# A change to a kernel

A Trainium2 kernel in Tile for eight cores. Each change is traced through the code before it is run; then its result is given, and at the end why.

## The inputs

From the reference program:

~~~python
D_MODEL = 1024
BATCH = 1
SEQ = 2048
DEPTH = 1
CHUNK = 64
D_MIX = D_MODEL
HEAD_DIM = 64
SB_HEADS = D_MIX // 2 // HEAD_DIM
SB_WIDTH = SB_HEADS * HEAD_DIM
SC_GROUPS = D_MIX // 4 // HEAD_DIM
SC_WIDTH = SC_GROUPS * HEAD_DIM
SG_HEADS = D_MIX // 4 // HEAD_DIM
SG_WIDTH = SG_HEADS * HEAD_DIM
SB_BLOCK = 128
SC_KERNEL = 3
SG_CHUNK = 128
D_FF = 4 * D_MODEL
PROJ_WIDTH = 3 * SB_WIDTH + 3 * SC_WIDTH + 2 * SG_WIDTH
N_MOD = 6
EPS = 1e-6
kernel_name = "hybrid_sb_conv_gmlp_adaln_trunk"
_drawn_inputs = setup_float32
def setup_float32(seed: int = 0) -> dict:
    key = jax.random.key(0)
    ks = jax.random.split(key, 16)
    f32 = jnp.float32
    L = DEPTH
    x = jax.random.normal(ks[0], (BATCH, SEQ, D_MODEL), f32)
    c = jax.random.normal(ks[1], (BATCH, D_MODEL), f32)
    ada_w = jax.random.normal(ks[2], (L, D_MODEL, N_MOD * D_MODEL), f32) * D_MODEL ** -0.5
    ada_b = jax.random.normal(ks[3], (L, N_MOD * D_MODEL), f32) * 0.02
    norm_mix_g = 1.0 + 0.02 * jax.random.normal(ks[4], (L, D_MODEL), f32)
    norm_mlp_g = 1.0 + 0.02 * jax.random.normal(ks[5], (L, D_MODEL), f32)
    w_in = jax.random.normal(ks[6], (L, D_MODEL, PROJ_WIDTH), f32) * D_MODEL ** -0.5
    conv_w = jax.random.normal(ks[7], (L, SC_KERNEL, SC_WIDTH), f32) * SC_KERNEL ** -0.5
    conv_b = jax.random.normal(ks[8], (L, SC_WIDTH), f32) * 0.02
    gmlp_norm_g = 1.0 + 0.02 * jax.random.normal(ks[9], (L, SG_WIDTH), f32)
    spatial_w = jax.random.normal(ks[10], (L, SG_HEADS, SG_CHUNK, SG_CHUNK), f32) * SG_CHUNK ** -0.5
    spatial_b = 1.0 + 0.1 * jax.random.normal(ks[11], (L, SG_HEADS, SG_CHUNK), f32)
    w_out = jax.random.normal(ks[12], (L, D_MIX, D_MODEL), f32) * D_MIX ** -0.5
    mlp_w1 = jax.random.normal(ks[13], (L, D_MODEL, D_FF), f32) * D_MODEL ** -0.5
    mlp_w2 = jax.random.normal(ks[14], (L, D_FF, D_MODEL), f32) * D_FF ** -0.5
    final_norm_g = 1.0 + 0.02 * jax.random.normal(ks[15], (D_MODEL,), f32)
    return {"x": x, "c": c, "ada_w": ada_w, "ada_b": ada_b,
            "norm_mix_g": norm_mix_g, "norm_mlp_g": norm_mlp_g, "w_in": w_in,
            "conv_w": conv_w, "conv_b": conv_b, "gmlp_norm_g": gmlp_norm_g,
            "spatial_w": spatial_w, "spatial_b": spatial_b, "w_out": w_out,
            "mlp_w1": mlp_w1, "mlp_w2": mlp_w2, "final_norm_g": final_norm_g}
def setup_float32(seed=0):
    import zlib
    import numpy as np
    out = dict(_drawn_inputs(seed))
    spreads = {}
    factors = {'norm_mix_g': 3.079,
     'norm_mlp_g': 13.314,
     'conv_b': 38.488,
     'gmlp_norm_g': 60.015,
     'spatial_b': 10.259,
     'final_norm_g': 7.772}
    for name, (base, spread) in spreads.items():
        noise = np.random.default_rng([zlib.crc32(name.encode()), seed]).standard_normal(out[name].shape)
        drawn = base * np.exp(spread * noise) if base else spread * noise
        out[name] = __import__('jax').numpy.asarray(drawn.astype(out[name].dtype))
    for name, factor in factors.items():
        out[name] = (out[name] * factor).astype(out[name].dtype)
    return out
def setup_inputs():
    return {k: jnp.asarray(v).astype(jnp.bfloat16) for k, v in setup_float32(0).items()}
~~~

## The kernel

This version passes the check below. Parts that the changes do not touch are left out, as marked.

~~~python
import ml_dtypes
import numpy as np
import concourse.bass as bass
import concourse.tile as tile
from concourse import mybir
ACT = mybir.ActivationFunctionType
ALU = mybir.AluOpType
BF = mybir.dt.bfloat16
F32 = mybir.dt.float32
ds = bass.ds
EPS = 1e-6
def input_shard_spec():
    return {}
def _nosync(tc, later, earlier):
    tc.add_manual_dep(
        later.ins,
        earlier.ins.name,
        mybir.DependencyInfo(mybir.DependencyClass.NoSync, mybir.DependencyReason.DATA),
        reason="order",
    )
def kernel(tc, ins, outs):
    nc = tc.nc
    out = outs[0]
    pid = nc.sync.partition_id()
    groups = [list(range(8))]
    bf = ml_dtypes.bfloat16
    cst = np.zeros((128, 3, 128), dtype=bf)
# ... lines 28 to 32 left out
    flag = np.ones((8, 1), dtype=np.float32)
    flag[0, 0] = 0.0
    flag_d = nc.inline_tensor(flag, name="flagf")
    sel = np.zeros((8, 4 * 128), dtype=bf)
    for i, r in enumerate((0, 1, 6, 7)):
        sel[r, i * 128:(i + 1) * 128] = 1.0
    sel_d = nc.inline_tensor(sel, name="selbf")
    id8_d = nc.inline_tensor(np.eye(8, dtype=np.float32), name="id8f")
    x_in = ins["x"]
    ada_w = ins["ada_w"]
    with (
        tc.sbuf_pool(name="keep", bufs=1) as keep,
        tc.sbuf_pool(name="work", bufs=2) as work,
# ... lines 46 to 52 stand in the diff
            return keep.tile(shape, dtype, name=name)
        _wk_n = [0]
        def wk(shape, dtype, tag, bufs=2):
            _wk_n[0] += 1
            return work.tile(shape, dtype, name=f"{tag}{_wk_n[0]}", tag=tag, bufs=bufs)
        ph_state = {"marker": None, "ops": []}
        def phase(set_name):
            mk = nc.scalar.preload_act_table_set(set_name)
            for o in ph_state["ops"]:
                _nosync(tc, mk, o)
            if ph_state["marker"] is not None:
                _nosync(tc, mk, ph_state["marker"])
            ph_state["marker"], ph_state["ops"] = mk, []
        def act(*a, **kw):
            i_ = nc.scalar.activation(*a, **kw)
            _nosync(tc, i_, ph_state["marker"])
            ph_state["ops"].append(i_)
            return i_
        LNEXP, SIG, GELU = "natural_log_exp_and_others", "sigmoid_and_others", "gelu_apprx_tanh_and_others"
        phase(LNEXP)
        mod1 = k1([8, 256], F32, "mod1")
        mod2 = k1([8, 512], F32, "mod2")
        rk = keep.tile([128, 8192], BF, name="rk", tag="R")
        recv = rk[:, 0:6144].rearrange("p (r w f) -> p r w f", r=8, w=3)
        mixr = [k1([128, 8, 128], BF, f"mixr{h}") for h in range(2)]
        def slot(tag, shape, dtype, name):
            return keep.tile(shape, dtype, name=name, tag=tag)
        cT = k1([128, 8], BF, "cT")
        nc.sync.dma_start(cT[:], ins["c"][0, :].rearrange("(k p) -> p k", p=128))
        early = slot("E", [128, 8, 1024], BF, "early")
        wa1 = early[:, 0:2, :].rearrange("p a b -> p (a b)").rearrange("p (k n) -> p k n", k=8)
        send = early[0:64, 2:8, :].rearrange("p a b -> p (a b)").rearrange("p (s w f) -> p s w f", s=8, w=3)
        nc.sync.dma_start(
            wa1, ada_w[0, :, ds(pid * 256, 256)].rearrange("(k p) n -> p k n", p=128)
        )
        xt = [k1([128, 1024], BF, f"x{h}") for h in range(2)]
        for h in range(2):
            nc.sync.dma_start(xt[h][:], x_in[0, ds(pid * 128 + 1024 * h, 128), :])
# ... lines 91 to 98 stand in the diff
        nc.sync.dma_start(xh[2:4, :], x_in[0, ds(pid * 128 + 1022, 2), :])
        vec = k1([32, 128], BF, "vec")
        nc.gpsimd.memset(vec[:], 0.0)
        nc.sync.dma_start(vec[0:8, :], ins["norm_mix_g"][0, :].rearrange("(k p) -> k p", p=128))
        nc.sync.dma_start(vec[8:16, :], ins["norm_mlp_g"][0, :].rearrange("(k p) -> k p", p=128))
        nc.sync.dma_start(vec[16:22, :], ins["conv_w"][0, :, :].rearrange("a (k p) -> (a k) p", p=128))
        nc.sync.dma_start(vec[22:24, :], ins["conv_b"][0, :].rearrange("(k p) -> k p", p=128))
# ... lines 106 to 132 stand in the diff
        gated.append(nc.sync.dma_start(ngB[:], ins["gmlp_norm_g"][0:1, :].partition_broadcast(128)))
        spw = k1([128, 4, 128], BF, "spw")
        gated.append(nc.sync.dma_start(spw[:], ins["spatial_w"][0, :, :, :].rearrange("h t s -> t h s")))
        gated2 = []
        selt = k1([8, 512], BF, "selt")
        gated.append(nc.sync.dma_start(selt[:], sel_d[:, :]))
        w2e = slot("W2", [128, 8192], BF, "w2e")
        wa2 = w2e[:, 0:4096].rearrange("p (k n) -> p k n", k=8)
        vTs = w2e[:, 4096:6144].rearrange("p (a b c) -> p a b c", a=2, b=2)
        gated2.append(nc.sync.dma_start(
            wa2, ada_w[0, :, ds(pid * 512 + 2048, 512)].rearrange("(k p) n -> p k n", p=128)
        ))
        ab2 = w2e[0:1, 6144:6656]
        gated2.append(nc.sync.dma_start(ab2, ins["ada_b"][:, ds(pid * 512 + 2048, 512)]))
        w_out = slot("WO", [128, 8, 1024], BF, "w_out")
        w_out_src = ins["w_out"][0, :, :].rearrange("(k p) n -> p k n", p=128)
        w1_src = ins["mlp_w1"][0, :, :].rearrange("(k p) n -> p k n", p=128)
        w2_src = ins["mlp_w2"][0, :, :].rearrange("(k p) n -> p k n", p=128)
        def load(dst, src, pieces=4):
            st = 8 // pieces
            return [nc.sync.dma_start(dst[:, st * j:st * j + st, :], src[:, st * j:st * j + st, :]) for j in range(pieces)]
# ... lines 154 to 162 stand in the diff
        nc.vector.memset(lnb[:], 2.0 ** -46)
        nc.gpsimd.memset(recv[64:128], 0.0)
        def sync_dep(later, earlier):
            tc.add_manual_dep(
                later.ins, earlier.ins.name,
                mybir.DependencyInfo(mybir.DependencyClass.Sync, mybir.DependencyReason.DATA), reason="gate",
            )
        with tc.collective(
            replica_groups=groups,
            shared_outs=[mod1[:], mod2[:], rk[:, 0:6144], mixr[0][:], mixr[1][:]],
            sems=5,
        ) as cc:
            sems = cc.sems
            ec = wk([128, 8], F32, "ec", 1)
            act(ec[:], cT[:], ACT.Exp, scale=-1.0)
            nc.vector.tensor_scalar(ec[:], ec[:], 1.0, None, ALU.add)
            rc = wk([128, 8], F32, "rc", 1)
            nc.vector.reciprocal(rc[:], ec[:])
            ca = k1([128, 8], BF, "ca")
            nc.vector.tensor_tensor(ca[:], cT[:], rc[:], ALU.mult)
            pm = ps([1, 256], tag="z", bufs=2)
            for k in range(8):
                nc.tensor.matmul(pm[:], ca[:, k:k + 1], wa1[:, k, :], start=k == 0, stop=k == 7)
            ms1 = wk([1, 256], F32, "m")
            nc.vector.tensor_tensor(ms1[:], pm[:], ab1[:], ALU.add)
            inc = cc.remote_dma_broadcast_einops(mod1[:], ms1[:], remote_sem=sems[0], repeat="R p f -> S (R p) f")
            cc.wait_inc(sems[0], inc, acquire=[mod1[:]])
            pv = ps([128, 32], BF, tag="z", bufs=2)
            nc.tensor.transpose(pv[:], vec[:], ident[0:32, 0:32])
            vT = k1([128, 32], F32, "vT")
            nc.vector.tensor_copy(vT[:], pv[:])
            def rstd_of(src, n, p, scale, junk, after=None):
                ss_ = wk([128, 1], F32, "ss")
                i_ = nc.scalar.activation(junk, src, ACT.Square, accum_out=ss_[0:p])
                if after is not None:
                    _nosync(tc, i_, after)
                lg = wk([128, 1], F32, "lg")
                act(lg[0:p], ss_[0:p], ACT.Ln, bias=epsb[0:p], scale=scale)
                r = wk([128, 1], F32, "rstd", 4)
# ... lines 202 to 221 stand in the diff
                                 start=True, stop=True, is_transpose=True)
            mT = k1([128, 8, 2], F32, "mT")
            gate1 = nc.vector.tensor_copy(mT[:], pt[:].rearrange("p j r -> p r j"))
            for g_ in gated:
                sync_dep(g_, gate1)
            mTf = mT[:].rearrange("p r j -> p (r j)")
            shT = mTf[:, 0:8]
            aT = k1([128, 8], F32, "aT")
            nc.vector.scalar_tensor_tensor(aT[:], mTf[:, 8:16], 1.0, vT[:, 0:8], ALU.add, ALU.mult)
            hT = slot("T4", [128, 8, 260], BF, "hT")
# ... lines 232 to 244 stand in the diff
                    pq = ps2([128, 2, 256])
                    for j in range(2):
                        c0 = which * 512 + (2 * mm + j) * 128
                        for k in range(8):
                            nc.tensor.matmul(
                                pq[:, j, :], win(k, c0, 128),
                                hT[:, k, 0:256],
                                start=k == 0, stop=k == 7,
                            )
                    for half in range(2):
                        dst = send[:, 4 * mm + half:4 * mm + half + 3:2, which, :]
                        src = pq[64 * half:64 * half + 64, :, :]
                        if half:
                            nc.vector.tensor_copy(dst, src)
                        else:
                            nc.scalar.copy(dst, src)
            inc = cc.remote_dma_broadcast_einops(
                recv[0:64].rearrange("p r w f -> p r (w f)"),
                send.rearrange("p s w f -> p s (w f)"),
# ... lines 264 to 269 stand in the diff
            kS = rk[:, 6144:8192].rearrange("p (a b c) -> p a b c", a=2, b=2)
            nc.gpsimd.memset(kS[64:128], 0.0)
            nc.gpsimd.memset(vTs[64:128], 0.0)
            gate2 = None
            ks_ops = []
            for half in range(2):
                for w_, dstt in ((1, kS), (2, vTs)):
                    for par in range(2):
                        src = recv[0:64, :, w_, 128 * half + par:128 * half + 128:2]
                        d_ = dstt[0:64, par, half, :].rearrange("p (r i) -> p r i", r=8)
                        i_ = (nc.vector.tensor_copy if w_ == 1 else nc.gpsimd.tensor_copy)(d_, src)
                        if w_ == 1:
                            ks_ops.append(i_)
                        if gate2 is None:
                            gate2 = i_
            for g_ in gated2:
                sync_dep(g_, gate2)
            def keys(t_, b, par):
                return t_[:, par, b // 4, 128 * (b % 4):128 * (b % 4) + 128]
            spT = k1([128, 4, 128], BF, "spT")
# ... lines 290 to 331 stand in the diff
                for par in range(2):
                    nc.tensor.matmul(p_[:, par, :], keys(vTs, b, par), ident[:, 0:64], start=b % 4 == 0 and par == 0,
                                     stop=True, skip_group_check=True)
            for j in range(2):
                nc.scalar.copy(vS[:, 4 * j:4 * j + 4, 0, :], pvS[j][:, :, 0, :])
                nc.vector.tensor_copy(vS[:, 4 * j:4 * j + 4, 1, :], pvS[j][:, :, 1, :])
            late = slot("E", [128, 4096], F32, "late")
            osend_t = [slot("OS", [64, 8, 128], BF, "osend0"), None]
            ring_t = slot("RB", [128, 6, 2, 512], F32, "ring")
            ring = [ring_t[:, i] for i in range(6)] + [
                late[:, 2048 + 1024 * i:3072 + 1024 * i].rearrange("p (a b) -> p a b", a=2) for i in range(2)
# ... lines 343 to 355 stand in the diff
                    ring_n[0] += 1
# ... lines 357 to 368 stand in the diff
                                compare_op=ALU.is_gt, fill=float(par), base=-par, channel_multiplier=-2,
                            )
                    tiles[c, b] = (bt, t0)
                phase(LNEXP)
                lgs = {}
                def stay(c, b):
# ... lines 375 to 381 stand in the diff
                    stay(*o_)
                for n_, (c, b) in enumerate(order):
                    bt, t0 = tiles[c, b]
                    if n_ + 2 < len(order):
                        stay(*order[n_ + 2])
# ... lines 387 to 408 stand in the diff
                            nc.tensor.matmul(
                                oP[:, tb, :], w[:, par, 128 * tb:128 * tb + 128], vS[:, b, par, :],
                                start=top and tb == 2 and par == 0, stop=True, skip_group_check=True,
                            )
# ... lines 413 to 419 stand in the diff
                        nc.scalar.copy(osend[:, s0:s0 + 4:2, :], p_[0:64])
                        nc.vector.tensor_copy(osend[:, s0 + 1:s0 + 4:2, :], p_[64:128])
            def send_half(half):
                inc = cc.remote_dma_broadcast_einops(
                    mixr[half][0:64], osend_t[half][:], remote_sem=sems[3 + half], rearrange="R p S f -> S p R f",
# ... lines 425 to 436 stand in the diff
            sgT = k1([128, 2, 256], BF, "sgT")
            for h in range(2):
# ... lines 439 to 445 stand in the diff
                sg = wk([128, 256], BF, "sg", 1)
                for hd in range(4):
# ... lines 448 to 466 stand in the diff
            m2T = k1([128, 8, 4], F32, "m2T")
            nc.vector.tensor_copy(m2T[:], pt2[:].rearrange("p j r -> p r j"))
            m2f = m2T[:].rearrange("p r j -> p (r j)")
# ... lines 470 to 475 stand in the diff
                sync_dep(g_, gate3)
            x1 = [late[:, 0:1024], late[:, 1024:2048]]
            hidA = slot("H", [128, 32, 128], BF, "hidA")
            hids = [hidA[:], late[:, 2048:4096].bitcast(BF).rearrange("p (a b) -> p a b", a=32)]
            h2t = slot("T4", [128, 2, 8, 130], BF, "h2t")
# ... lines 481 to 487 stand in the diff
                            lhs = mixr[half][:, 2 * k, :]
                        elif k < 6:
# ... lines 490 to 496 stand in the diff
            def mix_b(half):
                xr = x1[half]
                xm = wk([128, 1024], BF, "xn")
# ... lines 500 to 506 stand in the diff
                    if k % 2:
                        nc.vector.tensor_scalar(h2[:, k, :], p_[:, k], a2[:, k:k + 1], sh2[:, k:k + 1], ALU.mult, ALU.add)
                    else:
                        nc.scalar.activation(h2[:, k, :], p_[:, k], ACT.Identity, bias=sh2[:, k:k + 1], scale=a2[:, k:k + 1])
                return h2
            def mlp1(half, h2, f0, f1, alloc):
                hid = hids[half]
                for f4 in range(f0, f1):
                    ph = alloc([128, 4, 128])
                    for j in range(4):
                        f = 4 * f4 + j
                        for k in range(8):
                            nc.tensor.matmul(ph[:, j, :], w1[f // 8][:, k, 128 * (f % 8):128 * (f % 8) + 128], h2[:, k, :],
                                             start=k == 0, stop=k == 7)
                    rl = wk([128, 4, 128], BF, "rl")
                    nc.scalar.activation(rl[:], ph[:], ACT.Relu)
                    nc.vector.tensor_tensor(hid[:, 4 * f4:4 * f4 + 4, :], rl[:], rl[:], ALU.mult)
            pms = {}
            def mlp2(half, n, f0, f1):
                if f0 == 0:
                    pms[half, n] = ps([128, 512], tag="cP", bufs=2)
                for f in range(f0, f1):
                    nc.tensor.matmul(pms[half, n][:], hids[half][:, f, :], w2[f // 8][:, f % 8, 512 * n:512 * n + 512],
                                     start=f == 0, stop=f == 31)
            def mlp_end(half, n):
                xr = x1[half]
                sl = slice(512 * n, 512 * n + 512)
                tmp = wk([128, 512], F32, "m")
                nc.vector.tensor_tensor(tmp[:], pms[half, n][:], gB[1][:, sl], ALU.mult)
                nc.vector.tensor_tensor(xr[:, sl], xr[:, sl], tmp[:], ALU.add)
# ... lines 537 to 547 stand in the diff
                mlp2(0, n, 0, 8)
            mix_a(1)
            h2b = mix_b(1)
            fgB = slot("GM", [128, 1024], BF, "fgB")
            nc.sync.dma_start(fgB[:], ins["final_norm_g"][:].unsqueeze(0).partition_broadcast(128))
            RB2 = slot("RB", [128, 8, 1536], BF, "rb2")
            w1[3] = RB2[:, :, 0:1024]
            load(w1[3], w1_src[:, :, 3072:4096])
            w2[1] = slot("WO", [128, 8, 1024], BF, "w2_1")
            w2[2] = slot("R", [128, 8, 1024], BF, "w2_2")
            load(w2[2], w2_src[:, 16:24, :])
            load(w2[1], w2_src[:, 8:16, :])
# ... lines 560 to 566 stand in the diff
            w2[3] = slot("W0", [128, 8, 1024], BF, "w2_3")
            load(w2[3], w2_src[:, 24:32, :])
        fos = [wk([128, 1024], BF, "xn") for h in range(2)]
        fins = [slot("W1", [128, 8, 1024], BF, "finA"), slot("W2", [128, 8, 1024], BF, "finB")]
        with tc.collective(replica_groups=groups, shared_outs=[fins[0][:], fins[1][:]], sems=2) as cc:
            for half in range(2):
                if half == 0:
# ... lines 574 to 577 left out
                else:
                    sss = []
                    for n in range(2):
                        mlp2(1, n, 0, 32)
                        sss.append(mlp_end(1, n))
                st = wk([128, 1], F32, "ss")
                nc.vector.tensor_tensor(st[:], sss[0][:], sss[1][:], ALU.add)
                lg = wk([128, 1], F32, "lg")
# ... lines 586 to 590 left out
                inc = cc.remote_dma_broadcast_einops(fins[half][:], fo[:], remote_sem=cc.sems[half], repeat="R p f -> S p R f")
                cc.wait_inc(cc.sems[half], inc, acquire=[fins[half][:]])
# ... lines 593 to 595 left out
~~~

## The check

Each version is built for the chip and then run in the instruction-level simulator with its race detector on. The run must end, and the outputs must be finite and agree with the reference within bounds. A version can fail by a data race, a semaphore race, a deadlock, NaN or inf, wrong values, a read of memory that it has not written, or a refusal by the build. The simulator fills memory that was never written with NaN and refuses most reads of bytes that still belong to an earlier tile. Tile gives a tile its slot at its first write; tiles of one tag take their slots in the order in which the code first writes them, while other ready work may be reordered; a deadlock over slots is found when the kernel is built.

## Change 1, to the kernel above

~~~diff
--- before.py
+++ after.py
@@ -46,7 +46,7 @@
         tc.psum_pool(name="psum", bufs=1) as psum,
     ):
         _ps_n = [0]
-        def ps(shape, dtype=F32, tag="ps", bufs=5):
+        def ps(shape, dtype=F32, tag="ps", bufs=2):
             _ps_n[0] += 1
             return psum.tile(shape, dtype, name=f"{tag}{_ps_n[0]}", tag=tag, bufs=bufs)
         def k1(shape, dtype, name):
@@ -91,8 +91,23 @@
         c_bf = k1([128, 3, 128], BF, "c_bf")
         nc.sync.dma_start(c_bf[:].rearrange("p a b -> p (a b)"), cst_d[:, :])
         ident, tri, comp = c_bf[:, 0, :], c_bf[:, 1, :], c_bf[:, 2, :]
+        w_qk = slot("S0", [128, 8, 1024], BF, "w_qk")
+        w_v = slot("RB", [128, 8, 1536], BF, "w_v")
+        w_g = slot("H", [128, 8, 512], BF, "w_g")
+        w_cv = slot("W1", [128, 8, 1024], BF, "w_cv")
+        def win(k, c0, n):
+            if c0 < 1024:
+                return w_qk[:, k, c0:c0 + n]
+            if c0 < 1536:
+                return w_v[:, k, c0 - 1024:c0 - 1024 + n]
+            if c0 < 2304:
+                return w_cv[:, k, c0 - 1536:c0 - 1536 + n]
+            return w_g[:, k, c0 - 2304:c0 - 2304 + n]
+        w_in_src = ins["w_in"][0, :, :].rearrange("(k p) n -> p k n", p=128)
         ab1 = wk([1, 256], BF, "t_")
         nc.sync.dma_start(ab1[:], ins["ada_b"][:, ds(pid * 256, 256)])
+        for j in range(2):
+            nc.sync.dma_start(w_qk[:, 4 * j:4 * j + 4, 0:512], w_in_src[:, 4 * j:4 * j + 4, 0:512])
         xh = wk([4, 1024], BF, "w")
         x_pair = x_in[0, :, :].rearrange("(a two) d -> a two d", two=2)
         nc.sync.dma_start(xh[0:2, :], x_pair[ds((pid * 64 + 1023) & 1023, 1), :, :].rearrange("o two d -> (o two) d"))
@@ -106,27 +121,11 @@
         nc.sync.dma_start(vec[24:28, :], ins["spatial_b"][0, :, :])
         id8 = k1([8, 8], F32, "id8")
         nc.sync.dma_start(id8[:], id8_d[:, :])
-        w_qk = slot("S0", [128, 8, 1024], BF, "w_qk")
-        w_rb = slot("RB", [128, 8, 1536], BF, "w_rb")
-        w_b = slot("H", [128, 8, 512], BF, "w_b")
-        def win(k, c0, n):
-            if c0 < 1024:
-                return w_qk[:, k, c0:c0 + n]
-            if c0 < 1536:
-                return w_rb[:, k, c0 - 1024:c0 - 1024 + n]
-            if c0 < 1792:
-                return w_b[:, k, c0 - 1536:c0 - 1536 + n]
-            if c0 < 2304:
-                return w_rb[:, k, c0 - 1792 + 1024:c0 - 1792 + 1024 + n]
-            return w_rb[:, k, c0 - 2304 + 512:c0 - 2304 + 512 + n]
-        w_in_src = ins["w_in"][0, :, :].rearrange("(k p) n -> p k n", p=128)
-        nc.sync.dma_start(w_qk[:, :, 0:512], w_in_src[:, :, 0:512])
         gated = []
         gated.append(nc.sync.dma_start(w_qk[:, :, 512:1024], w_in_src[:, :, 512:1024]))
-        gated.append(nc.sync.dma_start(w_rb[:, :, 0:512], w_in_src[:, :, 1024:1536]))
-        gated.append(nc.sync.dma_start(w_rb[:, :, 512:1024], w_in_src[:, :, 2304:2816]))
-        gated.append(nc.sync.dma_start(w_rb[:, :, 1024:1536], w_in_src[:, :, 1792:2304]))
-        gated.append(nc.sync.dma_start(w_b[:, :, 0:256], w_in_src[:, :, 1536:1792]))
+        gated.append(nc.sync.dma_start(w_v[:, :, 0:512], w_in_src[:, :, 1024:1536]))
+        gated.append(nc.sync.dma_start(w_g[:], w_in_src[:, :, 2304:2816]))
+        gated.append(nc.sync.dma_start(w_cv[:, :, 0:768], w_in_src[:, :, 1536:2304]))
         flg = k1([128, 1], F32, "flg")
         gated.append(nc.sync.dma_start(flg[:], flag_d[ds(pid, 1), :].partition_broadcast(128)))
         ngB = k1([128, 256], BF, "ngB")
@@ -154,9 +153,8 @@
         w1 = [None] * 4
         w2 = [None] * 4
         gated2 += load(w_out, w_out_src)
-        for i in range(2):
-            w1[i] = slot(f"W{i}", [128, 8, 1024], BF, f"w1_{i}")
-            gated2 += load(w1[i], w1_src[:, :, 1024 * i:1024 * (i + 1)])
+        w1[0] = slot("W0", [128, 8, 1024], BF, "w1_0")
+        gated2 += load(w1[0], w1_src[:, :, 0:1024])
         epsb = k1([128, 1], F32, "epsb")
         nc.vector.memset(epsb[:], EPS)
         lnb = k1([128, 1], F32, "lnb")
@@ -202,20 +200,28 @@
                 act(r[0:p], lg[0:p], ACT.Exp, scale=-0.5)
                 return r
             xn = [wk([128, 1024], BF, "xn") for h in range(2)]
+            ss2 = wk([128, 2], F32, "ss2", 1)
+            nc.scalar.activation(xn[0][:], xt[0][:], ACT.Square, accum_out=ss2[:, 0:1])
+            nc.vector.tensor_tensor_reduce(
+                out=xn[1][:], in0=xt[1][:], in1=xt[1][:], op0=ALU.mult, op1=ALU.add,
+                scale=1.0, scalar=0.0, accum_out=ss2[:, 1:2],
+            )
+            lg2 = wk([128, 2], F32, "lg2", 1)
+            act(lg2[:], ss2[:], ACT.Ln, bias=epsb[:], scale=1.0 / 1024)
+            r2 = wk([128, 2], F32, "r2", 1)
+            act(r2[:], lg2[:], ACT.Exp, scale=-0.5)
             for h in range(2):
-                r = rstd_of(xt[h][:], 1024, 128, 1.0 / 1024, xn[h][:])
-                nc.vector.tensor_scalar(xn[h][:], xt[h][:], r[:], None, ALU.mult)
+                nc.vector.tensor_scalar(xn[h][:], xt[h][:], r2[:, h:h + 1], None, ALU.mult)
+            pts = []
+            for k in range(8):
+                if k % 3 == 0:
+                    pts.append(ps([128, 3, 256], BF, tag=("ps", "ps", "oP")[k // 3]))
+                pk = pts[-1][:, k % 3]
+                nc.tensor.transpose(pk[:, 0:128], xn[0][:, 128 * k:128 * (k + 1)], ident)
+                nc.tensor.transpose(pk[:, 128:256], xn[1][:, 128 * k:128 * (k + 1)], ident)
             xnh = wk([4, 1024], BF, "w")
             r = rstd_of(xh[:], 1024, 4, 1.0 / 1024, xnh[:])
             nc.vector.tensor_scalar(xnh[:], xh[:], r[0:4], None, ALU.mult)
-            pts = []
-            for k in range(8):
-                if k % 3 == 0:
-                    pts.append(ps([128, 3, 260], BF, bufs=3))
-                pk = pts[-1][:, k % 3]
-                nc.tensor.transpose(pk[:, 0:128], xn[0][:, 128 * k:128 * (k + 1)], ident)
-                nc.tensor.transpose(pk[:, 128:256], xn[1][:, 128 * k:128 * (k + 1)], ident)
-                nc.tensor.transpose(pk[:, 256:260], xnh[0:4, 128 * k:128 * (k + 1)], ident[0:4, 0:4])
             pt = ps([128, 2, 8], F32, tag="cP", bufs=2)
             for j in range(2):
                 nc.tensor.matmul(pt[:, j, :], mod1[:, 128 * j:128 * (j + 1)], id8[:],
@@ -232,13 +238,13 @@
             for k in range(8):
                 pk = pts[k // 3][:, k % 3]
                 if k % 2:
-                    nc.vector.tensor_scalar(hT[:, k, :], pk, aT[:, k:k + 1], shT[:, k:k + 1], ALU.mult, ALU.add)
+                    nc.vector.tensor_scalar(hT[:, k, 0:256], pk, aT[:, k:k + 1], shT[:, k:k + 1], ALU.mult, ALU.add)
                 else:
-                    nc.scalar.activation(hT[:, k, :], pk, ACT.Identity, bias=shT[:, k:k + 1], scale=aT[:, k:k + 1])
+                    nc.scalar.activation(hT[:, k, 0:256], pk, ACT.Identity, bias=shT[:, k:k + 1], scale=aT[:, k:k + 1])
             _alt = [0]
             def ps2(shape, dtype=F32):
                 _alt[0] += 1
-                t_ = (("ps", 3), ("z", 2), ("ps", 3), ("cP", 2), ("z", 2), ("ps", 3), ("cP", 2))[_alt[0] % 7]
+                t_ = (("ps", 2), ("z", 2), ("cP", 2), ("oP", 2))[_alt[0] % 4]
                 return ps(shape, dtype, tag=t_[0], bufs=t_[1])
             for which in range(3):
                 for mm in range(2):
@@ -264,6 +270,11 @@
                 remote_sem=sems[1], rearrange="R p S f -> S p R f",
             )
             cc.wait_inc(sems[1], inc, acquire=[rk[:, 0:6144]])
+            ph4 = ps([128, 8, 4], BF)
+            for k in range(8):
+                nc.tensor.transpose(ph4[:, k], xnh[0:4, 128 * k:128 * (k + 1)], ident[0:4, 0:4])
+            for k in range(8):
+                nc.vector.tensor_scalar(hT[:, k, 256:260], ph4[:, k], aT[:, k:k + 1], shT[:, k:k + 1], ALU.mult, ALU.add)
             nc.vector.tensor_scalar(hT[:, :, 256:258], hT[:, :, 256:258], flg[:], None, ALU.mult)
             vS = k1([128, 8, 2, 64], BF, "vS")
             qT = recv[:, :, 0, :]
@@ -290,42 +301,13 @@
             guv = []
             phase(GELU)
             for h in range(2):
-                pg = ps([128, 512], bufs=3)
+                pg = ps([128, 512], bufs=2)
                 for k in range(8):
                     nc.tensor.matmul(pg[:], hT[:, k, 128 * h:128 * h + 128], win(k, 2304, 512),
                                      start=k == 0, stop=k == 7)
                 g = k1([128, 512], BF, f"guv{h}")
                 act(g[:], pg[:], ACT.Gelu_apprx_tanh)
                 guv.append(g)
-            convT = k1([128, 2, 256], BF, "convT")
-            for cc_ in range(2):
-                pb, pc, phh = ps([128, 260], bufs=3), ps([128, 260], bufs=3), ps([128, 260], bufs=3)
-                for t_, base in ((pc, 1792), (phh, 2048), (pb, 1536)):
-                    c0 = base + 128 * cc_
-                    for k in range(8):
-                        nc.tensor.matmul(t_[:], win(k, c0, 128), hT[:, k, :], start=k == 0, stop=k == 7)
-                csb = wk([128, 260], F32, "m")
-                nc.scalar.copy(csb[:], pc[:])
-                u = wk([128, 2, 130], F32, "m")
-                u_op = nc.vector.tensor_tensor(u[:, :, 2:130], phh[:, 0:256].rearrange("p (a b) -> p a b", a=2),
-                                        csb[:, 0:256].rearrange("p (a b) -> p a b", a=2), ALU.mult)
-                for o_ in ks_ops:
-                    _nosync(tc, u_op, o_)
-                nc.vector.tensor_tensor(u[:, :, 0:2], phh[:, 256:260].rearrange("p (a b) -> p a b", a=2),
-                                        csb[:, 256:260].rearrange("p (a b) -> p a b", a=2), ALU.mult)
-                y = wk([128, 2, 128], F32, "yc", 1)
-                nc.vector.tensor_scalar(y[:], u[:, :, 2:130], vT[:, 20 + cc_:21 + cc_], vT[:, 22 + cc_:23 + cc_], ALU.mult, ALU.add)
-                nc.vector.scalar_tensor_tensor(y[:], u[:, :, 1:129], vT[:, 18 + cc_:19 + cc_], y[:], ALU.mult, ALU.add)
-                nc.vector.scalar_tensor_tensor(y[:], u[:, :, 0:128], vT[:, 16 + cc_:17 + cc_], y[:], ALU.mult, ALU.add)
-                nc.vector.tensor_tensor(
-                    convT[:, cc_, :].rearrange("p (a b) -> p a b", a=2),
-                    pb[:, 0:256].rearrange("p (a b) -> p a b", a=2), y[:], ALU.mult,
-                )
-            p_ = ps([128, 4, 128], BF, bufs=3)
-            for h in range(4):
-                nc.tensor.transpose(p_[:, h], spw[:, h, :], ident)
-            nc.vector.tensor_copy(spT[:], p_[:])
-            nc.vector.memset(spT[64:128, :, 0:64], 0.0)
             pvS = [ps([128, 4, 2, 64], tag="cP", bufs=2), ps([128, 4, 2, 64], tag="cP", bufs=2)]
             for b in range(8):
                 p_ = pvS[b // 4][:, b % 4]
@@ -343,13 +325,13 @@
             ]
             ring_n = [0]
             att = {}
-            def attention(half, chunks):
-                phase(SIG)
+            acc = {}
+            def attention(half, order):
                 if half and osend_t[1] is None:
                     osend_t[1] = slot("OS", [64, 8, 128], BF, "osend1")
                 osend = osend_t[half]
                 tiles = {}
-                order = [(c, b) for c in chunks for b in range(2 * c + 1, -1, -1)]
+                phase(SIG)
                 for c, b in order:
                     t0 = 256 if b == 2 * c + 1 else 0
                     bt = ring[ring_n[0] % 8]
@@ -357,12 +339,12 @@
                     for par in range(2):
                         z = ps([128, 512], tag="z", bufs=2)
                         r0 = 4 * (c % 2) + t0 // 128
-                        nc.tensor.matmul(
+                        att["last_z"] = nc.tensor.matmul(
                             z[:, t0:512], keys(kS, b, par),
                             qT[:, r0:4 * (c % 2) + 4, 128 * half:128 * half + 128],
                             start=True, stop=True,
                         )
-                        act(bt[:, par, t0:512], z[:, t0:512], ACT.Sigmoid, scale=-0.125 if par else 0.125)
+                        att["last_sig"] = act(bt[:, par, t0:512], z[:, t0:512], ACT.Sigmoid, scale=-0.125 if par else 0.125)
                         if b >= 2 * c:
                             att["last_sel"] = nc.gpsimd.affine_select(
                                 bt[:, par, t0:t0 + 256], bt[:, par, t0:t0 + 256], pattern=[[1, 256]],
@@ -375,7 +357,7 @@
                     bt, t0 = tiles[c, b]
                     m = wk([128, 512], F32, "m")
                     nc.vector.scalar_tensor_tensor(m[:, t0:], bt[:, 0, t0:], 1.0, bt[:, 1, t0:], ALU.subtract, ALU.mult)
-                    lg = wk([128, 512], BF, "lgm", 4)
+                    lg = wk([128, 512], BF, "lgm", 3)
                     att["last_ln"] = act(lg[:, t0:], m[:, t0:], ACT.Ln, bias=lnb[:], scale=-1.0)
                     lgs[c, b] = lg
                 for o_ in order[:2]:
@@ -387,22 +369,20 @@
                     lg = lgs[c, b]
                     top = b == 2 * c + 1
                     if top:
-                        cP = ps([128, 512], tag="cP", bufs=2)
-                        oP = ps([128, 4, 64], tag="oP", bufs=1)
-                        tiles[c] = (cP, oP)
-                    cP, oP = tiles[c]
-                    b16 = wk([128, 3, 512], BF, "b16")
-                    nc.gpsimd.tensor_copy(b16[:, 0:2, t0:], bt[:, :, t0:])
-                    nc.gpsimd.tensor_scalar(b16[:, 2, t0:], bt[:, 1, t0:], -1.0, 1.0, ALU.mult, ALU.add)
+                        acc[c] = (ps([128, 512], tag="cP", bufs=2), ps([128, 4, 64], tag="oP", bufs=2))
+                    cP, oP = acc[c]
+                    b16 = wk([128, 2, 512], BF, "b16", 3)
+                    nc.gpsimd.tensor_copy(b16[:, 0, t0:], bt[:, 0, t0:])
+                    nc.gpsimd.tensor_scalar(b16[:, 1, t0:], bt[:, 1, t0:], -1.0, 1.0, ALU.mult, ALU.add)
                     nc.tensor.matmul(cP[:, t0:], tri, lg[:, t0:], start=top, stop=True, skip_group_check=True)
-                    X = wk([128, 512], BF, "X")
+                    X = wk([128, 512], BF, "X", 3)
                     att["last_exp"] = act(X[:, t0:], cP[:, t0:], ACT.Exp)
                     if b:
                         nc.tensor.matmul(cP[:, t0:], comp, lg[:, t0:], start=False, stop=True, skip_group_check=True)
                     w = wk([128, 2, 512], BF, "w")
-                    nc.vector.tensor_tensor(w[:, 1, t0:], b16[:, 2, t0:], X[:, t0:], ALU.mult)
                     t_ = wk([128, 512], BF, "t_")
-                    nc.vector.tensor_tensor(t_[:, t0:], b16[:, 1, t0:], X[:, t0:], ALU.mult)
+                    nc.vector.tensor_tensor(t_[:, t0:], bt[:, 1, t0:], X[:, t0:], ALU.mult)
+                    nc.vector.tensor_tensor(w[:, 1, t0:], b16[:, 1, t0:], X[:, t0:], ALU.mult)
                     nc.vector.tensor_tensor(w[:, 0, t0:], b16[:, 0, t0:], t_[:, t0:], ALU.mult)
                     for tb in range(t0 // 128, 4):
                         for par in range(2):
@@ -413,7 +393,7 @@
                     if b == 0:
                         osb = wk([128, 4, 64], BF, "osb")
                         nc.vector.tensor_copy(osb[:], oP[:])
-                        p_ = ps([128, 2, 128], BF, tag="z", bufs=2)
+                        p_ = ps([128, 2, 128], BF, tag="oP", bufs=2)
                         for j in range(2):
                             nc.tensor.transpose(p_[:, j], osb[:, 2 * j:2 * j + 2, :].rearrange("p a b -> p (a b)"), ident)
                         s0 = 4 * (c % 2)
@@ -425,12 +405,45 @@
                 )
                 cc.wait_inc(sems[3 + half], inc, acquire=[mixr[half][:]])
                 return nc.vector.tensor_copy(mixr[half][64:128, 0:8:2, :], mixr[half][0:64, 1:8:2, :])
-            pm2 = ps([1, 512], bufs=3)
+            attention(0, ((1, 3), (1, 2), (1, 1), (0, 1), (1, 0), (0, 0)))
+            convT = k1([128, 2, 256], BF, "convT")
+            for cc_ in range(2):
+                def proj(base):
+                    t_ = ps([128, 260])
+                    c0 = base + 128 * cc_
+                    for k in range(8):
+                        nc.tensor.matmul(t_[:], win(k, c0, 128), hT[:, k, :], start=k == 0, stop=k == 7)
+                    return t_
+                pc = proj(1792)
+                csb = wk([128, 260], F32, "m")
+                nc.scalar.copy(csb[:], pc[:])
+                phh = proj(2048)
+                u = wk([128, 2, 130], F32, "m")
+                u_op = nc.vector.tensor_tensor(u[:, :, 2:130], phh[:, 0:256].rearrange("p (a b) -> p a b", a=2),
+                                               csb[:, 0:256].rearrange("p (a b) -> p a b", a=2), ALU.mult)
+                for o_ in ks_ops:
+                    _nosync(tc, u_op, o_)
+                nc.vector.tensor_tensor(u[:, :, 0:2], phh[:, 256:260].rearrange("p (a b) -> p a b", a=2),
+                                        csb[:, 256:260].rearrange("p (a b) -> p a b", a=2), ALU.mult)
+                pb = proj(1536)
+                y = wk([128, 2, 128], F32, "yc", 1)
+                nc.vector.tensor_scalar(y[:], u[:, :, 2:130], vT[:, 20 + cc_:21 + cc_], vT[:, 22 + cc_:23 + cc_], ALU.mult, ALU.add)
+                nc.vector.scalar_tensor_tensor(y[:], u[:, :, 1:129], vT[:, 18 + cc_:19 + cc_], y[:], ALU.mult, ALU.add)
+                nc.vector.scalar_tensor_tensor(y[:], u[:, :, 0:128], vT[:, 16 + cc_:17 + cc_], y[:], ALU.mult, ALU.add)
+                nc.vector.tensor_tensor(
+                    convT[:, cc_, :].rearrange("p (a b) -> p a b", a=2),
+                    pb[:, 0:256].rearrange("p (a b) -> p a b", a=2), y[:], ALU.mult,
+                )
+            p_ = ps([128, 4, 128], BF, bufs=2)
+            for h in range(4):
+                nc.tensor.transpose(p_[:, h], spw[:, h, :], ident)
+            nc.vector.tensor_copy(spT[:], p_[:])
+            nc.vector.memset(spT[64:128, :, 0:64], 0.0)
+            pm2 = ps([1, 512], bufs=2)
             for k in range(8):
                 nc.tensor.matmul(pm2[:], ca[:, k:k + 1], wa2[:, k, :], start=k == 0, stop=k == 7)
             ms2 = wk([1, 512], F32, "m")
             nc.vector.tensor_tensor(ms2[:], pm2[:], ab2, ALU.add)
-            attention(0, (1, 0))
             with tc.issue_after(att["last_sel"].ins):
                 inc = cc.remote_dma_broadcast_einops(mod2[:], ms2[:], remote_sem=sems[2], repeat="R p f -> S (R p) f")
             cc.wait_inc(sems[2], inc, acquire=[mod2[:]])
@@ -439,7 +452,7 @@
                 vn = wk([128, 256], BF, "vn", 1)
                 r = rstd_of(guv[h][:, 256:512], 256, 128, 1.0 / 256, vn[:], after=att["last_exp"])
                 nc.vector.scalar_tensor_tensor(vn[:], guv[h][:, 256:512], r[:], ngB[:], ALU.mult, ALU.mult)
-                pmx = ps([128, 256], bufs=3)
+                pmx = ps([128, 256], bufs=2)
                 for hd in range(4):
                     nc.tensor.matmul(pmx[:, 64 * hd:64 * hd + 64], spT[:, hd, :], vn[:, 64 * hd:64 * hd + 64],
                                      start=hd == 0, stop=True, skip_group_check=True)
@@ -448,19 +461,19 @@
                     sl = slice(64 * hd, 64 * hd + 64)
                     nc.vector.scalar_tensor_tensor(sg[:, sl], pmx[:, sl], vT[:, 24 + hd:25 + hd], guv[h][:, sl],
                                                    ALU.add, ALU.mult)
-                p_ = ps([128, 2, 128], BF, bufs=3)
+                p_ = ps([128, 2, 128], BF, bufs=2)
                 for j in range(2):
                     nc.tensor.transpose(p_[:, j], sg[:, 128 * j:128 * j + 128], ident)
                 nc.scalar.copy(sgT[:, :, 128 * h:128 * h + 128], p_[:])
             gate3 = send_half(0)
             gB = [slot("GM", [128, 1024], BF, "gmB"), k1([128, 1024], BF, "gfB")]
-            mod2b = wk([8, 512], BF, "X")
+            mod2b = wk([8, 512], BF, "X", 3)
             nc.scalar.copy(mod2b[:], mod2[:])
             for i in range(4):
-                p_ = ps([128, 512], bufs=3)
+                p_ = ps([128, 512], bufs=2)
                 nc.tensor.matmul(p_[:], selt[:, 128 * i:128 * i + 128], mod2b[:], start=True, stop=True)
                 nc.scalar.copy(gB[i // 2][:, 512 * (i % 2):512 * (i % 2) + 512], p_[:])
-            pt2 = ps([128, 4, 8], F32, bufs=3)
+            pt2 = ps([128, 4, 8], F32, bufs=2)
             for j in range(4):
                 nc.tensor.matmul(pt2[:, j, :], mod2[:, 128 * j:128 * (j + 1)], id8[:],
                                  start=True, stop=True, is_transpose=True)
@@ -470,6 +483,8 @@
             sh2 = m2f[:, 8:16]
             a2 = k1([128, 8], F32, "a2")
             nc.vector.scalar_tensor_tensor(a2[:], m2f[:, 16:24], 1.0, vT[:, 8:16], ALU.add, ALU.mult)
+            w1[1] = slot("W1", [128, 8, 1024], BF, "w1_1")
+            load(w1[1], w1_src[:, :, 1024:2048])
             w1[2] = slot("W2", [128, 8, 1024], BF, "w1_2")
             w2[0] = slot("S0", [128, 8, 1024], BF, "w2_0")
             for g_ in load(w1[2], w1_src[:, :, 2048:3072]) + load(w2[0], w2_src[:, 0:8, :]):
@@ -481,7 +496,7 @@
             def mix_a(half):
                 xr = x1[half]
                 for n in range(2):
-                    po = ps([128, 512], bufs=3)
+                    po = ps([128, 512], bufs=2)
                     order = [4, 5, 6, 7, 0, 1, 2, 3]
                     for i, k in enumerate(order):
                         if k < 4:
@@ -490,7 +505,9 @@
                             lhs = convT[:, k - 4, 128 * half:128 * half + 128]
                         else:
                             lhs = sgT[:, k - 6, 128 * half:128 * half + 128]
-                        nc.tensor.matmul(po[:], lhs, w_out[:, k, 512 * n:512 * n + 512], start=i == 0, stop=i == 7)
+                        i_ = nc.tensor.matmul(po[:], lhs, w_out[:, k, 512 * n:512 * n + 512], start=i == 0, stop=i == 7)
+                        if half == 0 and n == 0 and i == 4:
+                            _nosync(tc, i_, att["z1"])
                     sl = slice(512 * n, 512 * n + 512)
                     nc.vector.tensor_tensor(xr[:, sl], po[:], gB[0][:, sl], ALU.mult)
                     nc.gpsimd.tensor_tensor(xr[:, sl], xr[:, sl], xt[half][:, sl], ALU.add)
@@ -500,7 +517,7 @@
                 r = rstd_of(xr, 1024, 128, 1.0 / 1024, xm[:])
                 nc.vector.tensor_scalar(xm[:], xr, r[:], None, ALU.mult)
                 h2 = h2t[:, half, :, 0:128]
-                p_ = ps([128, 8, 128], BF, bufs=3)
+                p_ = ps([128, 8, 128], BF, bufs=2)
                 for k in range(8):
                     nc.tensor.transpose(p_[:, k], xm[:, 128 * k:128 * k + 128], ident)
                 for k in range(8):
@@ -537,11 +554,13 @@
                 ss_ = wk([128, 1], F32, "ssn", 4)
                 nc.scalar.activation(fos[half][:, sl], xr[:, sl], ACT.Square, accum_out=ss_[:])
                 return ss_
-            attention(1, (2,))
-            ps3 = lambda shape, dtype=F32: ps(shape, dtype, bufs=3)
+            attention(1, ((3, 7), (3, 6), (3, 5), (2, 5), (3, 4), (2, 4)))
+            att["z1"], att["sig1"] = att["last_z"], att["last_sig"]
+            attention(1, ((3, 3), (2, 3), (3, 2), (2, 2)))
+            ps3 = lambda shape, dtype=F32: ps(shape, dtype, bufs=2)
             mix_a(0)
             h2a = mix_b(0)
-            attention(1, (3,))
+            attention(1, ((3, 1), (2, 1), (3, 0), (2, 0)))
             send_half(1)
             mlp1(0, h2a, 0, 6, ps3)
             for n in range(2):
@@ -560,7 +579,7 @@
             _b = [0]
             def ps5(shape, dtype=F32):
                 _b[0] += 1
-                t_ = (("ps", 3), ("z", 2))[_b[0] % 2]
+                t_ = (("ps", 2), ("z", 2))[_b[0] % 2]
                 return ps(shape, dtype, tag=t_[0], bufs=t_[1])
             mlp1(0, h2a, 6, 8, ps5)
             mlp1(1, h2b, 0, 8, ps5)
~~~

### Trace

1. Inventory, hunk by hunk.
 - `ps` default bufs 5→2.
 - Win: `w_qk` (S0), `w_v` (RB), `w_g` (H) and `w_cv` (W1) replace `w_rb`/`w_b`; `win` is remapped, and the first `w_qk` load is split and moved up.
 - `w1[1]` moves out of `gated2` to after `a2`.
 - Norm: `ss2`, `lg2`, `r2`, with a `tensor_tensor_reduce` on VectorE; `pts` is 256 wide on tags ps, ps, oP; the `xnh` transposes move to `ph4`.
 - `ps2` cycles z, cP, oP, ps.
 - Conv, `spT` and `pm2` move behind `attention(0)`.
 - `attention` takes (c, b) lists; `acc` persists across calls; lgm 4→3, X 2→3; b16 becomes 2×512 with 3 bufs; oP gets 2 bufs, and its output transpose moves from z to oP.
 - `mix_a` gains a NoSync edge to `att["z1"]`.

2. Space. PSUM is ps 2 + z 2 + cP 2 + oP 2 = 8 banks, and the Trainium skill's PSUM page gives 8 per partition. Largest tiles: `pq` 2·256·4 = 2048 B, `pts` 3·256·2 = 1536 B, `ph` 2048 B, so each fits one bank. No `bufs=3` remains in the printed ps calls. SBUF: lgm −1024 B, X +1024 B, b16 2·6144/2 = 6144 B before against 3·2048 = 6144 B now, and three 8-byte tiles, padded, are about 96 B. H takes 8·512·2 = 8192 B against `hidA` 32·128·2 = 8192 B; W1 stays 16 KiB and RB 24 KiB. Growth is negligible.

3. Does `win` hit written columns? v at 1024..1535 gives `w_v` 0..511, loaded `[:, :, 0:512]`. Conv at 1536..2303 gives `w_cv` 0..767, loaded `0:768` from source 1536:2304. g at 2304 gives `w_g` 0..511, all loaded. q and k come from `w_qk`, two k-halves for 0:512 plus the gated 512:1024. `slot` is defined above the moved lines. All reads land on loaded bytes.

4. Do the slots change hands in time?
 - RB: `ring_t` is first written in `attention(0)`, while conv now runs after it. `w_v` holds only v columns, read by the which = 2 projections before; conv reads W1 and g reads H.
 - H: `hidA` is first written in `mlp1`, after the GELU matmuls.
 - W1: `load(w1[1], ...)` stands after the conv loop, so its DMA waits for conv matmuls. Nothing that conv needs is issued later on SP.
 - T4: `h2t` comes in `mix_b`, after conv read `hT`.

5. Norm hunk. The ACT Square writes `ss2[:, 0:1]` and the VectorE reduce `ss2[:, 1:2]`: disjoint words, both written before `lg2` reads them. `in0` and `in1` are the same SBUF tile, so one quadrant. The output is bf16 and `accum_out` is F32, so the sum is not stored in low precision. Σx² goes through Ln with scale 1/1024 and Exp −0.5, as `rstd_of` did. Whether the builder accepts the call's exact keywords is not shown; the Trainium skill does not say. No printed line gives a fault.

6. Halo columns. `hT[:, k, 0:256]` is written first, q/k/v and g read only within 0:256. `ph4` is [128,8,4] bf16, 64 B; each transpose writes 4 columns, 8 bytes starting on 4, so the pairs are aligned words. Then `hT[:, k, 256:260]`, then the `flg` multiply on 256:258, then conv reading `hT[:, k, :]`. `xnh` (tag w, 2 bufs) must survive until `ph4`; the next w tile is `w` in attention, later in code. Nothing is read unwritten.

7. oP slots with three claimants. In call 1, order (1,3),(1,2),(1,1),(0,1),(1,0),(0,0): `acc[1]` takes one oP at trip 1, `acc[0]` the other at (0,1). At (1,0), `p_` wants a third. Can that cycle? `nc.vector.tensor_copy(osb[:], oP[:])` is the last access of chunk 1's oP, and it precedes the transposes, so `p_` takes that slot. Chunk 0's oP lives until its own copy at (0,0), which needs nothing from a later tile. cP: two accumulators on two banks, after `pvS` is copied out.

8. Accumulation bits. Trip (1,3): t0 = 256, tri with start=True on columns 256:512 clears the bank. Trip (1,2): t0 = 0, start=False overwrites 0:256 where bits are clear and adds on 256:512. Chunks 1 and 0 are in different banks, so interleaving clears nothing foreign. oP starts at tb = 2, par = 0 only; tb 0 and 1 arrive later with clear bits. For half 1, (3,7) and (2,5) are each chunk's first trip and `top`; later calls carry no `top` and reuse `acc`. Between calls `mix_a` and `mix_b` use ps only, so the open accumulators keep their banks.

9. Coverage and ring. c = 3 gets b = 7,6,5,4 then 3,2 then 1,0; c = 2 gets 5,4 then 3,2 then 1,0. All 20 pairs over both halves, descending b per chunk. Ring slots: call 1 uses 0–5, call 2 6,7,0–3, call 3 4–7, call 4 0–3. A reuse's sigmoid waits for readers of an earlier call, whose Exps lie in an earlier LNEXP phase, ahead of the marker. No cycle. Diagonal selects occur only in calls 1 and 2, where b >= 2c holds.

10. lgm with 3 bufs: n, n+1, n+2 are live at once. `stay` of n+3 is written in trip n+1, after trip n's comp matmul, so its slot frees. The product: `t_ = bt[:,1]·X` with F32 by bf16, as `ca` already mixes bf16 and F32; `b16[:, 1]` is now 1 − bt1 and feeds `w[:, 1]`, so the algebra is unchanged. `bt` survives until `t_`, tracked as a reader.

11. Conv in ps with 2 bufs: pc, phh, then pb needs pc's slot, freed by the `csb` copy; the next pc needs phh's, freed by the second `u` write. m tiles: attention's, then `csb`, `u`, then `ms2`, each released by earlier-written readers. The `mod2` send follows `last_sel` of call 1, already traced.

12. `_nosync(tc, i_, att["z1"])`: `z1` is set after the first half-1 call, before `mix_a(0)`; both are PE matmuls, and `z1` depends on nothing in `mix_a`. i = 4 reads `mixr[0]`, whose send takes its data from `attention(0)` and is traced before `mix_a(0)`, so the other cores' sends cannot wait on it.

13. Weighing. No fault found. The riskiest new access is ring memory in RB while conv weights are still needed, closed by `w_cv = slot("W1", ...)` and `w_g = slot("H", ...)`. The remaining doubt is `tensor_tensor_reduce` at the build and slot orders across tags. The forecast is a pass.

Verdict before the run: it passes the check (chance of passing: 77 in 100).

### Result

The version passed the check.

## Why change 1 passed

A near version deadlocked:

~~~text
concourse.bass_interp.DeadlockException: Deadlock detected!
Tile w2_2_1627 (needed by I-1628, InstDMACopy from kernel.py::154) is waiting for a slot of tag 'R' of pool 'keep' (bufs=1); all of that tag's slots are held by rk_108.
Tile ps36_658 (needed by I-677, InstMatmult from kernel.py::418) is waiting for a slot of tag 'ps' of pool 'psum' (bufs=2); all of that tag's slots are held by ps37_659, ps38_660.
Tile ring_450 (needed by I-454, InstActivation from kernel.py::67) is waiting for a slot of tag 'RB' of pool 'keep' (bufs=1); all of that tag's slots are held by w_rb_122.
[cut]
~~~

From that version to this one:

~~~diff
--- before.py
+++ after.py
@@ -93,16 +93,15 @@
         ident, tri, comp = c_bf[:, 0, :], c_bf[:, 1, :], c_bf[:, 2, :]
         w_qk = slot("S0", [128, 8, 1024], BF, "w_qk")
-        w_rb = slot("RB", [128, 8, 1536], BF, "w_rb")
-        w_b = slot("H", [128, 8, 512], BF, "w_b")
+        w_v = slot("RB", [128, 8, 1536], BF, "w_v")
+        w_g = slot("H", [128, 8, 512], BF, "w_g")
+        w_cv = slot("W1", [128, 8, 1024], BF, "w_cv")
         def win(k, c0, n):
             if c0 < 1024:
                 return w_qk[:, k, c0:c0 + n]
             if c0 < 1536:
-                return w_rb[:, k, c0 - 1024:c0 - 1024 + n]
-            if c0 < 1792:
-                return w_b[:, k, c0 - 1536:c0 - 1536 + n]
+                return w_v[:, k, c0 - 1024:c0 - 1024 + n]
             if c0 < 2304:
-                return w_rb[:, k, c0 - 1792 + 1024:c0 - 1792 + 1024 + n]
-            return w_rb[:, k, c0 - 2304 + 512:c0 - 2304 + 512 + n]
+                return w_cv[:, k, c0 - 1536:c0 - 1536 + n]
+            return w_g[:, k, c0 - 2304:c0 - 2304 + n]
         w_in_src = ins["w_in"][0, :, :].rearrange("(k p) n -> p k n", p=128)
         ab1 = wk([1, 256], BF, "t_")
@@ -125,8 +124,7 @@
         gated = []
         gated.append(nc.sync.dma_start(w_qk[:, :, 512:1024], w_in_src[:, :, 512:1024]))
-        gated.append(nc.sync.dma_start(w_rb[:, :, 0:512], w_in_src[:, :, 1024:1536]))
-        gated.append(nc.sync.dma_start(w_rb[:, :, 512:1024], w_in_src[:, :, 2304:2816]))
-        gated.append(nc.sync.dma_start(w_rb[:, :, 1024:1536], w_in_src[:, :, 1792:2304]))
-        gated.append(nc.sync.dma_start(w_b[:, :, 0:256], w_in_src[:, :, 1536:1792]))
+        gated.append(nc.sync.dma_start(w_v[:, :, 0:512], w_in_src[:, :, 1024:1536]))
+        gated.append(nc.sync.dma_start(w_g[:], w_in_src[:, :, 2304:2816]))
+        gated.append(nc.sync.dma_start(w_cv[:, :, 0:768], w_in_src[:, :, 1536:2304]))
         flg = k1([128, 1], F32, "flg")
         gated.append(nc.sync.dma_start(flg[:], flag_d[ds(pid, 1), :].partition_broadcast(128)))
@@ -156,7 +154,6 @@
         w2 = [None] * 4
         gated2 += load(w_out, w_out_src)
-        for i in range(2):
-            w1[i] = slot(f"W{i}", [128, 8, 1024], BF, f"w1_{i}")
-            gated2 += load(w1[i], w1_src[:, :, 1024 * i:1024 * (i + 1)])
+        w1[0] = slot("W0", [128, 8, 1024], BF, "w1_0")
+        gated2 += load(w1[0], w1_src[:, :, 0:1024])
         epsb = k1([128, 1], F32, "epsb")
         nc.vector.memset(epsb[:], EPS)
@@ -412,18 +409,22 @@
             convT = k1([128, 2, 256], BF, "convT")
             for cc_ in range(2):
-                pb, pc, phh = ps([128, 260], bufs=2), ps([128, 260], bufs=2), ps([128, 260], bufs=2)
-                for t_, base in ((pc, 1792), (phh, 2048), (pb, 1536)):
+                def proj(base):
+                    t_ = ps([128, 260])
                     c0 = base + 128 * cc_
                     for k in range(8):
                         nc.tensor.matmul(t_[:], win(k, c0, 128), hT[:, k, :], start=k == 0, stop=k == 7)
+                    return t_
+                pc = proj(1792)
                 csb = wk([128, 260], F32, "m")
                 nc.scalar.copy(csb[:], pc[:])
+                phh = proj(2048)
                 u = wk([128, 2, 130], F32, "m")
                 u_op = nc.vector.tensor_tensor(u[:, :, 2:130], phh[:, 0:256].rearrange("p (a b) -> p a b", a=2),
-                                        csb[:, 0:256].rearrange("p (a b) -> p a b", a=2), ALU.mult)
+                                               csb[:, 0:256].rearrange("p (a b) -> p a b", a=2), ALU.mult)
                 for o_ in ks_ops:
                     _nosync(tc, u_op, o_)
                 nc.vector.tensor_tensor(u[:, :, 0:2], phh[:, 256:260].rearrange("p (a b) -> p a b", a=2),
                                         csb[:, 256:260].rearrange("p (a b) -> p a b", a=2), ALU.mult)
+                pb = proj(1536)
                 y = wk([128, 2, 128], F32, "yc", 1)
                 nc.vector.tensor_scalar(y[:], u[:, :, 2:130], vT[:, 20 + cc_:21 + cc_], vT[:, 22 + cc_:23 + cc_], ALU.mult, ALU.add)
@@ -483,4 +484,6 @@
             a2 = k1([128, 8], F32, "a2")
             nc.vector.scalar_tensor_tensor(a2[:], m2f[:, 16:24], 1.0, vT[:, 8:16], ALU.add, ALU.mult)
+            w1[1] = slot("W1", [128, 8, 1024], BF, "w1_1")
+            load(w1[1], w1_src[:, :, 1024:2048])
             w1[2] = slot("W2", [128, 8, 1024], BF, "w1_2")
             w2[0] = slot("S0", [128, 8, 1024], BF, "w2_0")
~~~

The likeliest place to break was `ring_t = slot("RB", ...)`. `attention(0, ...)` first writes it, yet conv is now coded after that call. It holds because `w_cv = slot("W1", ...)` keeps the conv weights out of RB: `w_v` is read only by the v projections, written earlier, so the ring's slot frees without conv. `w1[1]` takes W1 only after conv.

The near version kept two of conv's three weight blocks in `w_rb`. Its message says `ring_450` waits for tag 'RB' "held by w_rb_122". That tile's last readers are the `pc` and `phh` matmuls of conv's second trip. They queue behind `ps36_658`, which waits for a 'ps' slot held by `ps37_659` and `ps38_660`; by the naming order these are likely `pb`, `pc` and `phh` of the first trip. `pc` frees through the `csb` copy, whose tag `m` tile must follow attention's `m` tiles, and those need the ring. The `m` link is likely: the cut message does not name it. The 'R' wait is likely downstream.

The rule, from the stated Tile behaviour, is that tiles of one tag are first written in code order. `proj` also places each `ps` tile's matmuls after the read that frees its slot; whether that edit was needed is not run.

On a chip. No chip run of this version is shown, and a pass in the simulator leaves that open.

The trace in hindsight. The forecast was right. Step 4 decided it: RB holds only v columns when `ring_t` claims it, and W1 is reloaded after the conv loop. Step 13 named the same access as the riskiest, and the near version's message confirms that choice. Step 11 closed the `ps` rotation with the `csb` copy and the second `u` write, and listed the order of the `m` tiles, though not the cycle that order closes with RB.

The result settles two doubts: the builder accepts the `tensor_tensor_reduce` call (step 5), and the slot orders across tags have no cycle (steps 7, 9 and 11). No step rested on left-out lines.

To carry over. When a block is moved behind the first writer of a single-buffer tag, list every tile that the block still reads in that tag, and follow the block's other tags, whose tiles are first written in code order, back to that writer.
